# A change to a kernel

A Trainium2 kernel in raw Bass. Each change is traced through the code before it is run; then its result is given, and at the end why.

## The inputs

From the reference program:

~~~python
D_MODEL = 1024
BATCH = 1
SEQ = 128
DEPTH = 2
DEC_BATCH = 1
DEC_SEQ = 512
PAST_LEN = 128
GRID_W = 64
N_MIXERS = 2
N_RET_LAYERS = (DEPTH + 1) // 2
N_MLA_LAYERS = DEPTH // 2
RET_HEADS = 4
RET_DK = D_MODEL // RET_HEADS
RET_DV = 2 * RET_DK
RET_QK_WIDTH = RET_HEADS * RET_DK
RET_V_WIDTH = RET_HEADS * RET_DV
RET_CHUNK = 128
MLA_HEADS = 8
MLA_NOPE = 128
MLA_ROPE = 64
MLA_V = 128
MLA_Q_LORA = 384
MLA_KV_LORA = 256
ROPE_BASE = 10000.0
Q_BLOCK = 128
N_EXPERTS = 16
EC_CAPACITY_FACTOR = 2
EXPERT_FF = 1024
NORM_EPS = 1e-6
kernel_name = "hybrid_retention_mla_ec_diffusion_step"
~~~

The reference program's inputs, by name, type and shape:

~~~text
x_prompt: float32 [1, 128, 1024]
x_sample: float32 [1, 512, 1024]
state_ret_fwd: float32 [1, 1, 4, 256, 512]
state_ret_bwd: float32 [1, 1, 4, 256, 512]
cache_mla_ckv: float32 [1, 1, 128, 256]
cache_mla_krope: float32 [1, 1, 128, 64]
c: float32 [1, 1024]
c_ctx: float32 [1024]
ada_w: float32 [2, 1024, 6144]
ada_b: float32 [2, 6144]
norm_pre: float32 [2, 2, 1024]
norm_post: float32 [2, 2, 1024]
ret_w_in: float32 [1, 1024, 6144]
ret_decay_fwd: float32 [1, 4]
ret_decay_bwd: float32 [1, 4]
ret_w_out: float32 [1, 2048, 1024]
mla_w_in: float32 [1, 1024, 704]
mla_q_norm: float32 [1, 384]
mla_kv_norm: float32 [1, 256]
mla_w_q_b: float32 [1, 384, 1536]
mla_w_kv_b: float32 [1, 256, 2048]
mla_w_out: float32 [1, 1024, 1024]
moe_w_router: float32 [2, 1024, 16]
moe_w_gate: float32 [2, 16, 1024, 1024]
moe_w_up: float32 [2, 16, 1024, 1024]
moe_w_down: float32 [2, 16, 1024, 1024]
~~~

## The kernel

This version passes the check below. Parts that the changes do not touch are left out, as marked.

~~~python
from contextlib import ExitStack
import concourse.bass as bass
# ... lines 3 to 8 stand in the diff
P = 128
D = 1024
KD = D // P
NLAT = 4
NT = 5
LAT = NLAT * P
TOK = NT * P
# ... lines 16 to 18 left out
HALF = 512
SLOT = 4096
HEADS = 4
DK, DV = 256, 512
NE = 16
PAIRS = NE // 2
CAP = 64
CAPP = 16
ROWS = CAP + CAPP
MH = 8
QL, KVL, ROPE = 384, 256, 64
# ... lines 30 to 32 left out
UP, DOWN = 8, 4
PART = UNIT // 2
UNITS = NE * (UP + DOWN)
RAWS, SPLITS = 4, 6
AHEAD = SPLITS - 1
EPS = 1e-6
ATT_SCALE = float((128 + ROPE) ** -0.5)
class Chain:
    def __init__(self, eng, sem):
        self.eng, self.sem, self.base, self.n = eng, sem, 0, 0
    def link(self, ins):
        self.n += 1
        ins.then_inc(self.sem, 1)
        self.eng.wait_ge(self.sem, self.base + self.n)
    def enter(self, i, first, per):
        self.saved, self.per, self.turns_n = self.n, per, 0
        self.base, self.n = (i - first) * per + self.saved, 0
    def leave(self, turns):
        assert self.n == self.per, (self.n, self.per)
        self.base, self.n = 0, self.saved + turns * self.per
def trunk(nc, a, o, STAGE=9):
    ctx = ExitStack()
    with ctx:
        def sb(name, shape, stack=None, dt=F32):
            return (stack or ctx).enter_context(nc.sbuf_tensor(name, shape, dt))
        def sem(name):
            return ctx.enter_context(nc.semaphore(name))
# ... lines 60 to 64 left out
        B1 = sb("B1", [P, NT, D])
        B2 = sb("B2", [P, KD * TOK])
        GATE = sb("GATE", [P, 2, D])
        IDENT = sb("IDENT", [P, P])
        ONES = sb("ONES", [P, P])
        ADA = sb("ADA", [P, DEPTH, 6, KD, 2])
# ... lines 71 to 80 stand in the diff
        with ExitStack() as heads_memory:
            sb("OTHERS", [P, 6 * SLOT + 7552], heads_memory)
            ADA_LO = sb("ADA_LO", [P, 2, HALF], heads_memory, F32R)
        with ExitStack() as mixture_memory:
            RAW_W = sb("RAW_W", [P, RAWS, UNIT], mixture_memory)
            W_HI = sb("W_HI", [P, SPLITS, PART], mixture_memory, F32R)
            W_LO = sb("W_LO", [P, SPLITS, PART], mixture_memory, F32R)
            XET_HI = sb("XET_HI", [P, 2, KD, ROWS], mixture_memory, F32R)
# ... lines 89 to 96 stand in the diff
        HT = B2[:].rearrange("p (k t) -> p k t", k=KD)
        YB2 = B2[:].rearrange("p (t d) -> p t d", t=NT)
        ps = ctx.enter_context(nc.psum_tensor("ps", [P, 8, HALF], F32))
# ... lines 100 to 106 stand in the diff
        NHALF = small(NT)
# ... lines 108 to 114 stand in the diff
        def carve(tensor, width):
            at = [0]
            def take(*shape):
                n = 1
                for s in shape:
                    n *= s
                at[0] += n
                assert at[0] <= width, (at[0], width)
                view = tensor[:, at[0] - n:at[0]]
                if len(shape) == 2:
                    return view.rearrange("p (a b) -> p a b", a=shape[0])
                if len(shape) == 3:
                    return view.rearrange("p (a b c) -> p a b c", a=shape[0], b=shape[1])
                if len(shape) == 4:
                    return view.rearrange("p (a b c e) -> p a b c e", a=shape[0], b=shape[1], c=shape[2])
                return view
            return take
        take = carve(REGION, 8960)
        RAW = take(3, P)
        AROW = take(2, HALF)
        take = carve(REGION, 7552)
        STATE = take(2, HALF)
        QT, KT = take(2, TOK), take(2, TOK)
# ... lines 138 to 143 left out
        take = carve(WLAST, 2 * SLOT)
# ... lines 145 to 151 left out
        take = carve(HEADS_BUF[:], 2 * D)
        QX = take(2, 2, 2, P)
        YN = take(2, HALF)
        DTMP = QX.rearrange("p a b c e -> p (a b c e)")[:, 0:896]
# ... lines 156 to 171 stand in the diff
        KNT = take(2, NK * P)
        QNT = take(2, TOK)
        VP = take(D)
# ... lines 175 to 177 left out
        CKC = take(KVL)
# ... lines 179 to 184 left out
        take = carve(WLAST, 2 * SLOT)
        LATN = take(NT, WIN)
# ... lines 187 to 196 left out
        const_ready = sem("const_ready")
# ... lines 198 to 206 left out
        nt_ss, nt_rstd, nt_xn, nt_tr = sem("nt_ss"), sem("nt_rstd"), sem("nt_xn"), sem("nt_tr")
# ... lines 208 to 212 left out
        lu_ready, lg_ready, te_ready, dec_ready = sem("lu_ready"), sem("lg_ready"), sem("te_ready"), sem("dec_ready")
# ... lines 214 to 223 left out
        MA = {n: sem("att_" + n) for n in MLAN}
        def act_copy(out, in_, scale=1.0):
            return nc.scalar.activation(out, in_, ACT.Copy, scale=scale)
        NPRE, NPOST, COND, QN, KVN = 0, 32, 64, 80, 83
        COLS = 85
        def norm_col(kind, layer, sub):
            at = (NPRE if kind == "pre" else NPOST) + (layer * 2 + sub) * KD
            return NCOL[:, at:at + KD]
        def scale_col(layer, sub, k, c):
# ... lines 233 to 243 stand in the diff
        def first_part(p, first):
            base, place = first_unit(p, first)
            return 2 * base, 2 * place
        def turn_units(p, first):
            up = lambda e: [(e, w, q) for q in range(4) for w in range(2)]
            down = lambda e: [(e, 2, q) for q in range(4)]
# ... lines 250 to 259 stand in the diff
            return step * h + at
        ada_w = a["ada_w"].rearrange("l (k p) n -> l p k n", p=P)
        ret_in = a["ret_w_in"][0].rearrange("(k p) n -> p k n", p=P)
# ... lines 263 to 273 left out
        def _(sp):
# ... lines 275 to 291 left out
            def ada_loads(h, first):
                for t in range(NT):
                    for j in range(4):
# ... lines 295 to 298 left out
                        src = ada_w[layer, :, 2 * j:2 * j + 2, bass.ds(ada2_chunk(h, t) * HALF, HALF)]
# ... lines 300 to 319 left out
            sp.wait_ge(ada2_used, 40 * HEADS)
            sp.dma_start(X[:, 0:3, :], a["x_sample"][0, 0:3 * P, :].rearrange("(t p) d -> p t d", p=P)).then_inc(x_back, 16)
            sp.wait_ge(yt_mm, NT * HEADS)
            sp.dma_start(X[:, 3, :], a["x_sample"][0, 3 * P:4 * P, :]).then_inc(x_in, 16)
            sp.dma_start(X[:, NLAT, :], a["x_prompt"][0]).then_inc(x_in, 16)
            def mix_load(layer, base, place, i, unit, fresh):
                e, w, q = unit
                if not fresh:
                    sp.wait_ge(MS_["lo"], 2 * (layer * UNITS + base + i - RAWS + 1))
# ... lines 329 to 341 stand in the diff
                    mix_turn(layer, p, False)
                for q in range(4):
                    mix_load(layer, 24 * PAIRS - 4, 20, q, (NE - 1, 2, q), False)
            def mla_loads():
                sp.wait_ge(MS_["lo"], 2 * UNITS)
# ... lines 347 to 349 left out
                sp.wait_ge(MS_["used"], 2 * UNITS)
# ... lines 351 to 375 left out
            for t in range(NT):
                sp.wait_ge(x_ready, NT * (n_x - 1) + t + 1)
                dst = o["y_sample"][0, t * P:(t + 1) * P, :] if t < NLAT else o["y_prompt"][0]
                sp.dma_start(dst, X[:, t, :]).then_inc(stored, 16)
            sp.wait_ge(stored, 16 * NT)
        @block.gpsimd
        def _(pool):
            chain = Chain(pool, pool_chain)
            chain.link(nc.gpsimd.memset(IDENT[:], 0.0))
            nc.gpsimd.affine_select(out=IDENT[:], in_=IDENT[:], compare_op=ALU.not_equal, fill=1.0,
                                    base=0, pattern=[[-1, P]], channel_multiplier=1).then_inc(const_ready, 1)
            nc.gpsimd.memset(ONES[:], 1.0).then_inc(const_ready, 1)
# ... lines 388 to 394 stand in the diff
            pool.wait_ge(ada_mm, ADA_FIRST)
            nc.gpsimd.iota(DIFF, [[1, 896]], base=-384, channel_multiplier=-1, **kw).then_inc(const_ready, 1)
            def rstd(t, source, needs, ss, ms, out, ready):
# ... lines 398 to 425 left out
                norm_rstd(1, t - 3)
            def mix_pool(layer):
                pool.wait_ge(MS_["lg_mm"], layer + 1)
# ... lines 429 to 434 stand in the diff
                        norm_rstd(2, t - 2)
            if STAGE >= 2:
                mix_pool(0)
# ... lines 438 to 448 left out
        def _(act):
# ... lines 450 to 503 left out
            def ret_head(h, first, last):
# ... lines 505 to 540 left out
                for j in range(4):
# ... lines 542 to 546 left out
                    dst = o[("state_fwd", "state_bwd")[j // 2]].rearrange("a b h (m p) e -> (a b h) m p e", p=P)
# ... lines 548 to 558 left out
            for j in range(4):
                act.wait_ge(st_out[j], 16 * HEADS)
            def mix_act(layer):
# ... lines 562 to 568 stand in the diff
                    for i in range(lo, hi):
                        unit = (place + i) // 2
                        act.wait_ge(raw_in[unit % RAWS], 16 * (UNITS // RAWS * layer + unit // RAWS + 1) + 2 * (base - place))
                        if place + i >= SPLITS:
                            act.wait_ge(MS_["used"], b["used"] + base + i - SPLITS + 1)
                        at = i % 2 * PART
                        act_copy(W_HI[:, (place + i) % SPLITS], RAW_W[:, unit % RAWS, at:at + PART]).then_inc(MS_["hi"], 1)
                def sil(e, done):
                    act.wait_ge(MS_["used"], b["used"] + done)
                    nc.scalar.activation(HID[0:ROWS, :].rearrange("p (a n) -> p a n", a=2), ps[0:ROWS, 0:2, :], ACT.Silu).then_inc(MS_["sil"], 1)
                def hidden(e, done):
                    act.wait_ge(MS_["used"], b["used"] + done)
# ... lines 581 to 604 stand in the diff
                    base, place = first_part(p, first)
                    up_a, down_b, up_b, down_a = turn_parts(first)
                    at = AHEAD
                    def split_until(done):
# ... lines 609 to 614 stand in the diff
                        split_until(up_a + 2)
                        split_tokens(p + 1, 0, base + up_a)
# ... lines 617 to 625 stand in the diff
                        split_until(up_b + 2)
# ... lines 627 to 641 stand in the diff
                    if not layer:
                        norm_squares(n + 1, t - 2, x_ready, NT * n + t - 1)
                act.wait_ge(x_ready, NT * (n + 1))
            def mla_act():
                norm_act(2, 1, 0)
                for t in range(NT):
                    act.wait_ge(MA["lat_mm"], t + 1)
                    b = 2 * (t % 2)
                    act_copy(LATN[:, t, :], ps[:, b:b + 2, :].rearrange("p a n -> p (a n)")[:, 0:WIN]).then_inc(MA["lat_ev"], 1)
                    act.wait_ge(MA["lat_ev"], t + 1)
                    nc.scalar.activation(B1[:, t, 0:QL], LATN[:, t, 0:QL], ACT.Square, accum_out=LSS[:, t:t + 1]).then_inc(MA["lat_ss"], 1)
                    nc.scalar.activation(B1[:, t, QL:QL + KVL], LATN[:, t, QL:QL + KVL], ACT.Square, accum_out=LSS[:, NT + t:NT + t + 1]).then_inc(MA["lat_ss"], 1)
                gates_act(2)
                for kt in range(NK):
                    act.wait_ge(MA["kv_tr"], kt + 1)
                    for c in range(2):
                        dst, src = KVT[:, c, kt * P:(kt + 1) * P], ps[:, 6 + kt % 2, c * P:(c + 1) * P]
# ... lines 659 to 667 left out
                for kt in range(NK):
                    for half in range(2):
                        act.wait_ge(MA["vv_mm"], 2 * kt + half + 1)
                        dst = B1[:, kt, half * HALF:(half + 1) * HALF] if kt < NT else VP[:, half * HALF:(half + 1) * HALF]
# ... lines 672 to 718 left out
        def _(dve):
# ... lines 720 to 753 left out
                return V_.tensor_tensor(g, g, norm_col("post", layer, sub).unsqueeze(2).to_broadcast([P, KD, 2]), ALU.mult)
# ... lines 755 to 805 left out
            def ret_head(h, first, final):
# ... lines 807 to 836 left out
                for t in range(NT + 1):
# ... lines 838 to 850 left out
                    if t >= 1:
                        u = t - 1
                        dve.wait_ge(rsy_ready, NT * h + u + 1)
                        for half in range(2):
                            dve.wait_ge(out_mm, 2 * NT * h + 2 * u + half + 1)
                            dst = B1[:, u, half * HALF:(half + 1) * HALF]
# ... lines 857 to 881 left out
            def mix_dve(layer):
# ... lines 883 to 886 left out
                dve.wait_ge(MS_["lgt"], b["lgt"] + 1)
                chain.link(V_.tensor_reduce(MX, logits, AX, ALU.max))
                V_.tensor_tensor(LGS, logits, MX.unsqueeze(2).to_broadcast([P, NT, NE]), ALU.subtract).then_inc(MS_["lgs"], 1)
                dve.wait_ge(MS_["ex"], b["ex"] + 1)
                chain.link(V_.tensor_reduce(RC, LGS, AX, ALU.add))
                chain.link(V_.reciprocal(RC, RC))
                V_.tensor_tensor(AFF, LGS, RC.unsqueeze(2).to_broadcast([P, NT, NE]), ALU.mult).then_inc(MS_["aff"], 1)
# ... lines 894 to 913 stand in the diff
                        slot, at = (place + i) % SPLITS, i % 2 * PART
                        V_.tensor_tensor(W_LO[:, slot], RAW_W[:, (place + i) // 2 % RAWS, at:at + PART],
                                         W_HI[:, slot].bitcast(F32), ALU.subtract).then_inc(MS_["lo"], 1)
                def rest_of(out, src, hi):
                    return V_.tensor_tensor(out, src, hi.bitcast(F32), ALU.subtract)
                def hidden_lo(e):
                    for half in range(2):
# ... lines 921 to 957 stand in the diff
                    V_.tensor_tensor(hid, hid, ps[0:ROWS, 2:4, :], ALU.mult).then_inc(MS_["h"], 1)
                def accumulate(pair, tiles):
                    for t in tiles:
                        for half in range(2):
# ... lines 962 to 973 stand in the diff
                dve.wait_ge(MS_["zero"], b["zero"] + 1)
                def turn(p, first, last):
                    base, place = first_part(p, first)
                    up_a, down_b, up_b, down_a = turn_parts(first)
                    at = AHEAD
                    def split_until(done):
# ... lines 980 to 993 stand in the diff
                        split_until(up_a + 3)
                        split_tokens(p + 1, 0)
# ... lines 996 to 1004 stand in the diff
                    split_until(up_b)
                    hidden(2 * p + 1)
                    if not last:
                        split_until(up_b + 3)
# ... lines 1009 to 1026 stand in the diff
                    if not layer:
                        normalise(n + 1, t - 2)
                dve.wait_ge(x_ready, NT * (n + 1))
# ... lines 1030 to 1103 left out
        def _(pe):
            T = nc.tensor
            def mm(out, lhsT, rhs, first, last):
                return T.matmul(out, lhsT, rhs, start=first, stop=last)
            def tr(out, in_, n=P):
                return T.transpose(out, in_, IDENT[0:n, 0:n])
# ... lines 1110 to 1261 left out
            pe.wait_ge(out_acc, 2 * NT * HEADS)
            norm_pe(1)
            pe.wait_ge(st_ev, 4 * HEADS)
            def mix_pe(layer):
                b = {n: layer * v for n, v in per_layer.items()}
                pe.wait_ge(wr_in, 16 * (layer + 1))
                for k in range(KD):
                    mm(ps[0:NE, 0, :], WR[:, k, :], HT[:, k, 0:LAT], k == 0, k == KD - 1)
                for k in range(KD):
                    last = mm(ps[0:NE, 1, 0:P], WR[:, k, :], HT[:, k, LAT:TOK], k == 0, k == KD - 1)
# ... lines 1272 to 1297 stand in the diff
                    for i, (x, w) in enumerate(((0, W_HI), (0, W_LO), (1, W_HI))):
                        for half in range(2):
                            last = mm(ps[0:ROWS, out + half, :], tokens[x][:, k, :], w[:, slot, half * HALF:(half + 1) * HALF],
                                      k == 0 and i == 0, k == KD - 1 and i == 2)
                    last.then_inc(MS_["used"], 1)
                def up(n, place, par, lo, hi):
                    tokens = (XET_HI[:, par], XET_LO[:, par])
                    for i in range(lo, hi):
                        part(n + i, place + i, 2 * (i // 2 % 2), tokens, i // 4 * 2 + i % 2)
# ... lines 1307 to 1309 left out
                def hidden_tr(e):
                    pe.wait_ge(MS_["h"], b["h"] + e + 1)
                    for c in range(KD):
# ... lines 1313 to 1376 stand in the diff
                    pe.wait_ge(MS_["t_lo"], b["t_lo"] + 4 * p + 2)
                    if not first:
                        pe.wait_ge(MS_["y_lo"], b["y_lo"] + 2 * p)
                    down(base + up_b, place + up_b, 0, 4)
                    if not first:
                        pe.wait_ge(MS_["c_ev"], b["c_ev"] + 10 * p)
# ... lines 1383 to 1386 left out
                    turn(p, False, False)
                turn(PAIRS - 1, False, True)
                base, place = first_part(PAIRS, False)
# ... lines 1390 to 1396 stand in the diff
                combine(PAIRS - 1, range(NT))
            def mla_pe():
                pe.wait_ge(gate_ev, 8)
# ... lines 1400 to 1421 left out
                for kt in range(NK):
                    if kt >= 2:
                        pe.wait_ge(MA["kv_ev"], kt - 1)
                    for c in range(2):
                        src = CKC[:, c * P:(c + 1) * P] if kt == 0 else LATN[:, kt - 1, QL + c * P:QL + (c + 1) * P]
# ... lines 1427 to 1536 left out
    grid, half = 64, ROPE // 2
# ... lines 1538 to 1561 left out
~~~

## The check

Each version is built for the chip and then run in the instruction-level simulator with its race detector on. The run must end, and the outputs must be finite and agree with the reference within bounds. A version can fail by a data race, a semaphore race, a deadlock, NaN or inf, wrong values, a read of memory that it has not written, or a refusal by the build. The simulator fills memory that was never written with NaN and refuses most reads of bytes that still belong to an earlier tile.

## Change 1, to the kernel above

~~~diff
--- before.py
+++ after.py
@@ -3,6 +3,7 @@
 from concourse import mybir
 F32 = mybir.dt.float32
 F32R = mybir.dt.float32r
+U32 = mybir.dt.uint32
 ALU = mybir.AluOpType
 ACT = mybir.ActivationFunctionType
 AX = mybir.AxisListType.X
@@ -71,10 +72,12 @@
         NCOL = sb("NCOL", [P, 88])
         BCOL = sb("BCOL", [P, DEPTH, 48])
         CS = sb("CS", [P, 2, NLAT, ROPE])
-        SLOTNO = sb("SLOTNO", [P, CAP])
         STEP1 = sb("STEP1", [P, LAT])
+        WR = sb("WR", [P, KD, NE])
+        IDX = sb("IDX", [P, ROWS], dt=U32)
+        ROWI = sb("ROWI", [P, PAIRS], dt=U32)
         COND_HL = sb("COND_HL", [P, KD, 4], dt=F32R)
-        SMALL = sb("SMALL", [P, 144])
+        SMALL = sb("SMALL", [P, 145])
         with ExitStack() as mixer_memory:
             W = sb("W", [P, 6, SLOT], mixer_memory)
             REGION = sb("REGION", [P, 8960], mixer_memory)
@@ -89,8 +92,7 @@
             XET_LO = sb("XET_LO", [P, 2, KD, ROWS], mixture_memory, F32R)
             HTE_HI = sb("HTE_HI", [P, KD, ROWS], mixture_memory, F32R)
             HTE_LO = sb("HTE_LO", [P, KD, ROWS], mixture_memory, F32R)
-            CT_HI = sb("CT_HI", [P, NT, P], mixture_memory, F32R)
-            CT_LO = sb("CT_LO", [P, NT, P], mixture_memory, F32R)
+            CT = sb("CT", [P, NT, P], mixture_memory, F32R)
             YE_HI = sb("YE_HI", [P, 2, D], mixture_memory, F32R)
             YE_LO = sb("YE_LO", [P, 2, D], mixture_memory, F32R)
             MIXREG = sb("MIXREG", [P, 3 * TOK], mixture_memory)
@@ -100,7 +102,7 @@
         small_at = [0]
         def small(n):
             small_at[0] += n
-            assert small_at[0] <= 144
+            assert small_at[0] <= 145
             return SMALL[:, small_at[0] - n:small_at[0]]
         SSN, MSN, RSTDN = small(NT), small(NT), small(NT)
         SSU, MSU, RSTDU = small(NT), small(NT), small(NT)
@@ -108,7 +110,7 @@
         LG = small(8)
         NLGB, LGB513 = small(4), small(4)
         LU, LV, LW = small(8), small(8), small(8)
-        TPOS = small(2)
+        TPOS = small(3)
         KDEC = small(2)
         BST, MV, RV, RSY = small(6), small(2 * NT), small(NT), small(NT)
         EPSC, IDLE = small(1), small(1)
@@ -156,16 +158,22 @@
         HID = MIXREG[:, 0:D]
         take = carve(GATE[:].rearrange("p c d -> p (c d)"), 2 * D)
         XET = take(2, KD, ROWS)
-        OH = take(NT, 2, CAP)
-        take = carve(STEP1, LAT)
-        WR = take(KD, NE)
+        OHP = take(NE, CAPP)
         AFF = take(NT, NE)
-        POST = take(NT, NE)
         LGS = take(NT, NE)
         MX = take(NT)
         RC = take(NT)
-        M8 = take(8)
-        WK, SEL, POS = (MIXREG[:, i * TOK:(i + 1) * TOK] for i in range(3))
+        RG = take(2, PAIRS)
+        PRG = take(2, PAIRS)
+        take = carve(MIXREG[:], 3 * TOK)
+        WK, LT = take(TOK), take(TOK)
+        PICK = take(2, ROWS)
+        PM = take(NE, CAPP)
+        take = carve(B1[:].rearrange("p t d -> p (t d)"), NLAT * D)
+        XG = take(D)
+        take(D)
+        XETP = take(KD, NE, CAPP)
+        xn_rows = nc.dram_tensor("xn_rows", [LAT, D], F32).ap()
         take = carve(REGION, 8960)
         KVT = take(2, NK * P)
         KRT = take(NK * P)
@@ -233,11 +241,11 @@
             return ADA[:, layer, 3 * sub + 1, k, c:c + 1]
         def shift_col(layer, sub, k, c):
             return ADA[:, layer, 3 * sub, k, c:c + 1]
-        MIXN = ("lg_mm", "lt_ev", "lgt", "lgs", "ex", "aff", "afft", "pos_tr", "post", "oh", "ohg",
-                "hi", "lo", "used", "xh", "xl", "t_lo", "y_lo", "ct_lo", "sil", "h", "t_mm", "t_ev", "y_ev",
-                "ct_mm", "ct_ev", "c_mm", "c_ev", "x_mm", "xt_ev", "zero")
+        MIXN = ("lg_mm", "lt_ev", "lgt", "lgs", "ex", "aff", "afft", "pick", "pick_tr", "rows", "ohp", "xp_mm", "xp_ev",
+                "hi", "lo", "used", "xh", "xl", "t_lo", "y_lo", "sil", "h", "t_mm", "t_ev", "y_ev",
+                "xg_tr", "xt_ev", "xtp", "ct", "c_mm", "c_ev", "zero")
         MS_ = {n: sem("mix_" + n) for n in MIXN}
-        wr_in = sem("wr_in")
+        wr_in, xn_out, xg_in = sem("wr_in"), sem("xn_out"), sem("xg_in")
         raw_in = [sem(f"raw_in{s}") for s in range(RAWS)]
         def first_unit(p, first):
             return (0, 0) if first else (24 * p - 4, 20)
@@ -250,10 +258,9 @@
             return up(0) + up(1) + down(0) if first else up(2 * p) + down(2 * p - 1) + up(2 * p + 1) + down(2 * p)
         def turn_parts(first):
             return (2 * UP, 2 * UP, 4 * UP, 4 * UP + 2 * DOWN) if first else (2 * UP, 2 * UP + 2 * DOWN, 4 * UP + 2 * DOWN, 4 * UP + 4 * DOWN)
-        per_layer = dict(lg_mm=1, lt_ev=1, lgt=1, lgs=1, ex=1, aff=1, afft=1, pos_tr=1, post=1, oh=PAIRS, ohg=PAIRS,
-                         hi=2 * UNITS, lo=2 * UNITS, used=2 * UNITS, xh=2 * PAIRS, xl=2 * PAIRS, t_lo=2 * NE, y_lo=NE, ct_lo=2 * PAIRS, sil=NE, h=NE, t_mm=2 * NE,
-                         t_ev=2 * NE, y_ev=NE, ct_mm=2 * PAIRS, ct_ev=2 * PAIRS, c_mm=10 * PAIRS,
-                         c_ev=10 * PAIRS, x_mm=3 * PAIRS, xt_ev=3 * PAIRS, zero=1)
+        per_layer = dict(lg_mm=1, lt_ev=1, lgt=1, lgs=1, ex=1, aff=1, afft=1, pick=2, pick_tr=2, rows=1, ohp=1, xp_mm=2, xp_ev=2,
+                         hi=2 * UNITS, lo=2 * UNITS, used=2 * UNITS, xh=2 * PAIRS, xl=2 * PAIRS, t_lo=2 * NE, y_lo=NE, sil=NE, h=NE, t_mm=2 * NE,
+                         t_ev=2 * NE, y_ev=NE, xg_tr=PAIRS, xt_ev=PAIRS, xtp=PAIRS, ct=PAIRS, c_mm=10 * PAIRS, c_ev=10 * PAIRS, zero=1)
         ADA_TILES = [(0, 2, 4), (0, 2, 5), (1, 3, 0), (1, 3, 1), (1, 3, 2)]
         def ada2_chunk(h, t):
             _, step, at = ADA_TILES[t]
@@ -329,13 +336,20 @@
                 src = a[("moe_w_gate", "moe_w_up", "moe_w_down")[w]][layer].rearrange("e (q k p) n -> e q p k n", p=P, k=2)
                 slot = (place + i) % RAWS
                 sp.dma_start(RAW_W[:, slot].rearrange("p (k n) -> p k n", k=2), src[bass.ds(e, 1)][0, q]).then_inc(raw_in[slot], 16)
+            def store_rows(layer):
+                for t in range(NLAT):
+                    sp.wait_ge(nt_xn, NT * (2 * layer + 1) + t + 1)
+                    sp.dma_start(xn_rows[t * P:(t + 1) * P, :], B1[:, t, :]).then_inc(xn_out, 16)
             def mix_turn(layer, p, first):
                 base, place = first_unit(p, first)
                 for i, unit in enumerate(turn_units(p, first)):
+                    if first and i == RAWS:
+                        store_rows(layer)
                     mix_load(layer, base, place, i, unit, first and i < RAWS)
             def mix_all(layer):
-                sp.wait_ge(*((MS_["lg_mm"], layer) if layer else (dec_ready, 5 * HEADS)))
-                sp.dma_start(WR, a["moe_w_router"][layer].rearrange("(k p) e -> p k e", p=P)).then_inc(wr_in, 16)
+                if layer:
+                    sp.wait_ge(MS_["lg_mm"], layer)
+                sp.dma_start(WR[:], a["moe_w_router"][layer].rearrange("(k p) e -> p k e", p=P)).then_inc(wr_in, 16)
                 sp.wait_ge(*((MA["mo_mm"], 2 * NT) if layer else (v_mm, NT * HEADS)))
                 mix_turn(layer, 0, True)
                 with sp.Fori(1, PAIRS) as p:
@@ -388,7 +402,7 @@
             nc.gpsimd.memset(EPSC, EPS).then_inc(const_ready, 1)
             nc.gpsimd.memset(NHALF, -0.5).then_inc(const_ready, 1)
             kw = dict(allow_small_or_imprecise_dtypes=True)
-            nc.gpsimd.iota(SLOTNO[:], [[1, CAP]], base=1, channel_multiplier=0, **kw).then_inc(const_ready, 1)
+            nc.gpsimd.iota(TPOS[:, 2:3], [[1, 1]], base=1, channel_multiplier=1, **kw).then_inc(const_ready, 1)
             nc.gpsimd.iota(STEP1[:], [[1, LAT]], base=1, channel_multiplier=0, **kw).then_inc(const_ready, 1)
             nc.gpsimd.iota(TPOS[:, 0:1], [[1, 1]], base=P - 1, channel_multiplier=-1, **kw).then_inc(const_ready, 1)
             nc.gpsimd.iota(TPOS[:, 1:2], [[1, 1]], base=0, channel_multiplier=1, **kw).then_inc(const_ready, 1)
@@ -429,6 +443,36 @@
                 nc.gpsimd.memset(YB2, 0.0)
                 nc.gpsimd.memset(YE_HI[:, 1].bitcast(F32), 0.0)
                 nc.gpsimd.memset(YE_LO[:, 1].bitcast(F32), 0.0).then_inc(MS_["zero"], 1)
+                b = {n: layer * v for n, v in per_layer.items()}
+                def fetch_rows(pair):
+                    if pair:
+                        pool.wait_ge(MS_["xg_tr"], b["xg_tr"] + pair)
+                    nc.gpsimd.indirect_dma_start(out=XG, out_offset=None, in_=xn_rows,
+                                                 in_offset=bass.IndirectOffsetOnAxis(ap=ROWI[:, pair:pair + 1], axis=0)).then_inc(xg_in, 16)
+                def prompt_columns(pair):
+                    if pair:
+                        pool.wait_ge(MS_["xl"], b["xl"] + 2 * pair)
+                    for e in range(2):
+                        last = nc.gpsimd.tensor_copy(XET[:, e, :, CAP:ROWS], XETP[:, :, 2 * pair + e, :])
+                    last.then_inc(MS_["xtp"], 1)
+                def combine_rows(pair):
+                    if pair:
+                        pool.wait_ge(MS_["c_mm"], b["c_mm"] + 10 * pair)
+                    nc.gpsimd.tensor_scalar(CT[:, 0:NLAT, :].rearrange("p t n -> p (t n)"), STEP1[:], RG[:, 0, pair:pair + 1], None, ALU.is_equal)
+                    nc.gpsimd.tensor_scalar(CT[:, NLAT, :], STEP1[:, 0:P], PRG[:, 0, pair:pair + 1], None, ALU.is_equal).then_inc(MS_["ct"], 1)
+                pool.wait_ge(MS_["rows"], b["rows"] + 1)
+                pool.wait_ge(xn_out, 16 * NLAT * (layer + 1))
+                fetch_rows(0)
+                pool.wait_ge(MS_["xp_ev"], b["xp_ev"] + 2)
+                prompt_columns(0)
+                fetch_rows(1)
+                prompt_columns(1)
+                for pair in range(PAIRS):
+                    if pair + 2 < PAIRS:
+                        fetch_rows(pair + 2)
+                    combine_rows(pair)
+                    if pair + 2 < PAIRS:
+                        prompt_columns(pair + 2)
                 for t in range(NT + 2):
                     update_rstd(2 * layer + 1, t)
                     if not layer:
@@ -562,7 +606,7 @@
                 b = {n: layer * v for n, v in per_layer.items()}
                 norm_act(2 * layer + 1, layer, 1)
                 act.wait_ge(MS_["lg_mm"], b["lg_mm"] + 1)
-                act_copy(SEL[0:NE], ps[0:NE, 0:2, :].rearrange("p a n -> p (a n)")[:, 0:TOK]).then_inc(MS_["lt_ev"], 1)
+                act_copy(LT[0:NE], ps[0:NE, 0:2, :].rearrange("p a n -> p (a n)")[:, 0:TOK]).then_inc(MS_["lt_ev"], 1)
                 act.wait_ge(MS_["lgs"], b["lgs"] + 1)
                 nc.scalar.activation(LGS, LGS, ACT.Exp).then_inc(MS_["ex"], 1)
                 def split_hi(base, place, lo, hi):
@@ -581,24 +625,34 @@
                     for half in range(2):
                         act.wait_ge(MS_["t_mm"], b["t_mm"] + 2 * e + half + 1)
                         act_copy(HTE_HI[:, 4 * half:4 * half + 4, :], ps[:, 6 + half, 0:4 * ROWS].rearrange("p (c r) -> p c r", c=4)).then_inc(MS_["t_ev"], 1)
-                def expert_out(odd, done):
+                def expert_out(pair, odd, done):
                     act.wait_ge(MS_["used"], b["used"] + done)
                     at = 64 * odd
-                    act_copy(YE_HI[at:at + CAP, 0, :].rearrange("p (a n) -> p a n", a=2), ps[0:CAP, 4:6, :])
-                    act_copy(YE_HI[at:at + CAPP, 1, :].rearrange("p (a n) -> p a n", a=2), ps[CAP:ROWS, 4:6, :]).then_inc(MS_["y_ev"], 1)
+                    act_copy(YE_HI[at:at + CAP, 0, :].rearrange("p (a n) -> p a n", a=2), ps[0:CAP, 4:6, :], RG[at:at + CAP, 1, bass.ds(pair, 1)])
+                    act_copy(YE_HI[at:at + CAPP, 1, :].rearrange("p (a n) -> p a n", a=2), ps[CAP:ROWS, 4:6, :],
+                             PRG[at:at + CAPP, 1, bass.ds(pair, 1)]).then_inc(MS_["y_ev"], 1)
+                def modulated(pair):
+                    act.wait_ge(MS_["xg_tr"], b["xg_tr"] + pair + 1)
+                    act.wait_ge(MS_["xl"], b["xl"] + 2 * pair)
+                    for k in range(KD):
+                        src = ps[:, 6 + k // 4, k % 4 * P:(k % 4 + 1) * P].rearrange("p (e r) -> p e r", e=2)
+                        last = nc.scalar.activation(XET[:, :, k, 0:CAP], src, ACT.Identity, scale=scale_col(layer, 1, k, 0), bias=shift_col(layer, 1, k, 0))
+                    last.then_inc(MS_["xt_ev"], 1)
+                def prompt_modulated():
+                    act.wait_ge(MS_["xp_mm"], b["xp_mm"] + 2)
+                    for k in range(4, KD):
+                        src = ps[:, k // 2 - 2, k % 2 * 256:(k % 2 + 1) * 256].rearrange("p (e r) -> p e r", e=NE)
+                        last = nc.scalar.activation(XETP[:, k], src, ACT.Identity, scale=scale_col(layer, 1, k, 1), bias=shift_col(layer, 1, k, 1))
+                    last.then_inc(MS_["xp_ev"], 1)
                 def split_tokens(pair, odd, done):
-                    act.wait_ge(MS_["xt_ev"], b["xt_ev"] + 3 * (pair + 1))
+                    act.wait_ge(MS_["xt_ev"], b["xt_ev"] + pair + 1)
+                    act.wait_ge(MS_["xtp"], b["xtp"] + pair + 1)
                     if done is not None:
                         act.wait_ge(MS_["used"], b["used"] + done)
                     act_copy(XET_HI[:, odd], XET[:, odd]).then_inc(MS_["xh"], 1)
-                def combine_rows(pair):
-                    for half in range(2):
-                        act.wait_ge(MS_["ct_mm"], b["ct_mm"] + 2 * pair + half + 1)
-                        if half == 0:
-                            act_copy(CT_HI[:, 0:4, :], ps[:, 6, :].rearrange("p (t n) -> p t n", t=4)).then_inc(MS_["ct_ev"], 1)
-                        else:
-                            act_copy(CT_HI[:, 4, :], ps[:, 7, 0:P]).then_inc(MS_["ct_ev"], 1)
                 split_hi(0, 0, 0, AHEAD)
+                prompt_modulated()
+                modulated(0)
                 split_tokens(0, 0, None)
                 split_tokens(0, 1, None)
                 def turn(p, first, last):
@@ -609,6 +663,9 @@
                         nonlocal at
                         split_hi(base, place, at, done + AHEAD)
                         at = done + AHEAD
+                    if not last:
+                        split_until(6)
+                        modulated(p + 1)
                     split_until(up_a)
                     sil(2 * p, base + up_a)
                     if not last:
@@ -617,9 +674,7 @@
                     split_until(down_b + 4 * first)
                     hidden(2 * p, base + down_b)
                     if not first:
-                        expert_out(1, base + down_b)
-                        split_until(down_b + 5)
-                        combine_rows(p - 1)
+                        expert_out(p - 1, 1, base + down_b)
                     split_until(up_b)
                     sil(2 * p + 1, base + up_b)
                     if not last:
@@ -627,15 +682,14 @@
                         split_tokens(p + 1, 1, base + up_b)
                     split_until(down_a)
                     hidden(2 * p + 1, base + down_a)
-                    expert_out(0, base + down_a)
+                    expert_out(p, 0, base + down_a)
                 turn(0, True, False)
                 with act.Fori(1, PAIRS - 1) as p:
                     turn(p, False, False)
                 turn(PAIRS - 1, False, True)
                 split_hi(*first_part(PAIRS, False), AHEAD, 2 * DOWN)
-                combine_rows(PAIRS - 1)
                 gates_act(2 * layer + 1)
-                expert_out(1, 2 * UNITS)
+                expert_out(PAIRS - 1, 1, 2 * UNITS)
                 n = 2 * layer + 1
                 for t in range(NT + 2):
                     update_squares(n, t, YB2, B1[:, t % NT, :], MS_["c_ev"], b["c_ev"] + 10 * (PAIRS - 1) + 2 * (t + 1))
@@ -894,20 +948,27 @@
                 dve.wait_ge(MS_["afft"], b["afft"] + 1)
                 V_.tensor_copy(WK[0:NE, 0:LAT], ps[0:NE, 1, :])
                 chain.link(V_.tensor_copy(WK[0:NE, LAT:TOK], ps[0:NE, 2, 0:P]))
-                for lo, hi, cap in ((0, LAT, CAP), (LAT, TOK, CAPP)):
-                    for _ in range(cap // 8):
-                        chain.link(V_.max(M8[0:NE], WK[0:NE, lo:hi]))
-                        chain.link(V_.match_replace(WK[0:NE, lo:hi], M8[0:NE], WK[0:NE, lo:hi], -1.0))
-                chain.link(V_.tensor_scalar(SEL[0:NE], WK[0:NE], 0.0, None, ALU.is_lt))
-                V_.tensor_tensor_scan(POS[0:NE, 0:LAT], SEL[0:NE, 0:LAT], SEL[0:NE, 0:LAT], 0.0, ALU.add, ALU.max)
-                chain.link(V_.tensor_tensor_scan(POS[0:NE, LAT:TOK], SEL[0:NE, LAT:TOK], SEL[0:NE, LAT:TOK], 0.0, ALU.add, ALU.max))
-                V_.tensor_tensor(POS[0:NE], POS[0:NE], SEL[0:NE], ALU.mult).then_inc(MS_["aff"], 1)
-                dve.wait_ge(MS_["pos_tr"], b["pos_tr"] + 1)
-                V_.tensor_copy(POST, ps[:, 3, 0:NT * NE].rearrange("p (t e) -> p t e", t=NT)).then_inc(MS_["post"], 1)
-                dve.wait_ge(MS_["post"], b["post"] + 1)
-                def one_hot(out, pair):
-                    return V_.tensor_tensor(out, SLOTNO[:].unsqueeze(1).unsqueeze(1).to_broadcast([P, NT, 2, CAP]),
-                                            POST[:, :, bass.ds(2 * pair, 2)].unsqueeze(3).to_broadcast([P, NT, 2, CAP]), ALU.is_equal)
+                V_.memset(PRG, 0.0)
+                for lo, hi, cap, at in ((0, LAT, CAP, 0), (LAT, TOK, CAPP, CAP)):
+                    for r in range(at, at + cap, 8):
+                        best = PICK[0:NE, 1, r:r + 8]
+                        chain.link(V_.max(best, WK[0:NE, lo:hi]))
+                        V_.max_index(IDX[0:NE, r:r + 8], best, WK[0:NE, lo:hi])
+                        chain.link(V_.match_replace(WK[0:NE, lo:hi], best, WK[0:NE, lo:hi], -1.0))
+                V_.tensor_scalar(PICK[0:NE, 0, :], IDX[0:NE], 1.0, None, ALU.add).then_inc(MS_["pick"], 1)
+                dve.wait_ge(MS_["pick"], b["pick"] + 1)
+                V_.tensor_tensor(PM[0:NE], IDENT[0:NE, 0:NE].unsqueeze(2).to_broadcast([NE, NE, CAPP]),
+                                 PICK[0:NE, 0, CAP:ROWS].unsqueeze(1).to_broadcast([NE, NE, CAPP]), ALU.mult).then_inc(MS_["pick"], 1)
+                dve.wait_ge(MS_["pick_tr"], b["pick_tr"] + 1)
+                for odd in range(2):
+                    at = 64 * odd
+                    of = lambda lo, hi: ps[lo:hi, 3, 0:2 * NE].rearrange("p (w q o) -> p w q o", w=2, o=2)[:, :, :, odd]
+                    V_.tensor_copy(PRG[at:at + CAPP], of(CAP, ROWS))
+                    last = V_.tensor_copy(RG[at:at + CAP], of(0, CAP))
+                chain.link(last)
+                V_.tensor_scalar(ROWI[:], RG[:, 0, :], -1.0, None, ALU.add).then_inc(MS_["rows"], 1)
+                dve.wait_ge(MS_["pick_tr"], b["pick_tr"] + 2)
+                V_.tensor_scalar(OHP.rearrange("p e r -> p (e r)"), ps[:, 2, 0:NE * CAPP], TPOS[:, 2:3], None, ALU.is_equal).then_inc(MS_["ohp"], 1)
                 def split_lo(base, place, lo, hi):
                     for i in range(lo, hi):
                         dve.wait_ge(MS_["hi"], b["hi"] + base + i + 1)
@@ -921,37 +982,25 @@
                         dve.wait_ge(MS_["t_ev"], b["t_ev"] + 2 * e + half + 1)
                         rest_of(HTE_LO[:, 4 * half:4 * half + 4, :], ps[:, 6 + half, 0:4 * ROWS].rearrange("p (c r) -> p c r", c=4),
                                 HTE_HI[:, 4 * half:4 * half + 4, :]).then_inc(MS_["t_lo"], 1)
-                def expert_out_lo(e, odd):
-                    dve.wait_ge(MS_["y_ev"], b["y_ev"] + e + 1)
+                def expert_out_lo(pair, odd):
+                    dve.wait_ge(MS_["y_ev"], b["y_ev"] + 2 * pair + odd + 1)
                     at = 64 * odd
                     v = lambda y: y.rearrange("p (a n) -> p a n", a=2)
-                    rest_of(v(YE_LO[at:at + CAP, 0, :]), ps[0:CAP, 4:6, :], v(YE_HI[at:at + CAP, 0, :]))
-                    rest_of(v(YE_LO[at:at + CAPP, 1, :]), ps[CAP:ROWS, 4:6, :], v(YE_HI[at:at + CAPP, 1, :])).then_inc(MS_["y_lo"], 1)
-                def combine_lo(pair):
-                    dve.wait_ge(MS_["ct_ev"], b["ct_ev"] + 2 * (pair + 1))
-                    rest_of(CT_LO[:, 0:4, :], ps[:, 6, :].rearrange("p (t n) -> p t n", t=4), CT_HI[:, 0:4, :]).then_inc(MS_["ct_lo"], 1)
-                    rest_of(CT_LO[:, 4, :], ps[:, 7, 0:P], CT_HI[:, 4, :]).then_inc(MS_["ct_lo"], 1)
+                    for lo, hi, u, gates in ((0, CAP, 0, RG), (CAP, ROWS, 1, PRG)):
+                        to = slice(at, at + hi - lo)
+                        last = V_.scalar_tensor_tensor(v(YE_LO[to, u, :]), ps[lo:hi, 4:6, :], gates[to, 1, bass.ds(pair, 1)],
+                                                       v(YE_HI[to, u, :].bitcast(F32)), ALU.mult, ALU.subtract)
+                    last.then_inc(MS_["y_lo"], 1)
                 def split_tokens(pair, odd):
                     dve.wait_ge(MS_["xh"], b["xh"] + 2 * pair + odd + 1)
                     rest_of(XET_LO[:, odd], XET[:, odd], XET_HI[:, odd]).then_inc(MS_["xl"], 1)
-                def gather_rows(pair):
-                    one_hot(OH, pair).then_inc(MS_["oh"], 1)
-                def gated_rows(pair):
-                    chain.link(one_hot(OH, pair))
-                    V_.tensor_tensor(OH, OH, AFF[:, :, bass.ds(2 * pair, 2)].unsqueeze(3).to_broadcast([P, NT, 2, CAP]),
-                                     ALU.mult).then_inc(MS_["ohg"], 1)
-                def modulated(pair, step):
-                    dve.wait_ge(MS_["x_mm"], b["x_mm"] + 3 * pair + step + 1)
-                    u = step // 2
-                    for k in ((0, 1, 2, 3), (4, 5, 6, 7), range(KD))[step]:
-                        if u == 0:
-                            src = ps[:, 6 + k // 4, k % 4 * P:(k % 4 + 1) * P].rearrange("p (e r) -> p e r", e=2)
-                            dst = XET[:, :, k, 0:CAP]
-                        else:
-                            src = ps[:, 6, 2 * CAPP * k:2 * CAPP * (k + 1)].rearrange("p (e r) -> p e r", e=2)
-                            dst = XET[:, :, k, CAP:ROWS]
-                        last = V_.tensor_scalar(dst, src, scale_col(layer, 1, k, u), shift_col(layer, 1, k, u), ALU.mult, ALU.add)
-                    last.then_inc(MS_["xt_ev"], 1)
+                def prompt_modulated():
+                    dve.wait_ge(MS_["xp_mm"], b["xp_mm"] + 1)
+                    dve.wait_ge(xn_out, 16 * NLAT * (layer + 1))
+                    for k in range(4):
+                        src = ps[:, 4 + k // 2, k % 2 * 256:(k % 2 + 1) * 256].rearrange("p (e r) -> p e r", e=NE)
+                        last = V_.tensor_scalar(XETP[:, k], src, scale_col(layer, 1, k, 1), shift_col(layer, 1, k, 1), ALU.mult, ALU.add)
+                    last.then_inc(MS_["xp_ev"], 1)
                 def hidden(e):
                     dve.wait_ge(MS_["sil"], b["sil"] + e + 1)
                     hid = HID[0:ROWS, :].rearrange("p (a n) -> p a n", a=2)
@@ -962,12 +1011,9 @@
                             dve.wait_ge(MS_["c_mm"], b["c_mm"] + 10 * pair + 2 * t + half + 1)
                             dst = YB2[:, t, half * HALF:(half + 1) * HALF]
                             V_.tensor_tensor(dst, ps[:, 6 + half, :], dst, ALU.add).then_inc(MS_["c_ev"], 1)
-                gather_rows(0)
                 split_lo(0, 0, 0, 2)
-                for step in range(3):
-                    modulated(0, step)
-                    if step < 2:
-                        split_lo(0, 0, 2 + step, 3 + step)
+                prompt_modulated()
+                split_lo(0, 0, 2, 4)
                 split_tokens(0, 0)
                 split_lo(0, 0, 4, AHEAD)
                 split_tokens(0, 1)
@@ -980,14 +1026,6 @@
                         nonlocal at
                         split_lo(base, place, at, done + AHEAD)
                         at = done + AHEAD
-                    if not last:
-                        gather_rows(p + 1)
-                        for step in range(3):
-                            split_until(4 * step + 5)
-                            modulated(p + 1, step)
-                    if not first:
-                        split_until(up_a - 2)
-                        gated_rows(p - 1)
                     split_until(up_a)
                     hidden(2 * p)
                     if not last:
@@ -996,9 +1034,7 @@
                     split_until(down_b + 4 * first)
                     hidden_lo(2 * p)
                     if not first:
-                        expert_out_lo(2 * p - 1, 1)
-                        split_until(down_b + 5)
-                        combine_lo(p - 1)
+                        expert_out_lo(p - 1, 1)
                         for t in range(NT):
                             split_until(min(down_b + 9 + 2 * t, up_b))
                             accumulate(p - 1, (t,))
@@ -1009,18 +1045,14 @@
                         split_tokens(p + 1, 1)
                     split_until(down_a)
                     hidden_lo(2 * p + 1)
-                    expert_out_lo(2 * p, 0)
+                    expert_out_lo(p, 0)
                 turn(0, True, False)
                 with dve.Fori(1, PAIRS - 1) as p:
-                    chain.enter(p, 1, 1)
                     turn(p, False, False)
-                chain.leave(PAIRS - 2)
                 turn(PAIRS - 1, False, True)
-                gated_rows(PAIRS - 1)
                 split_lo(*first_part(PAIRS, False), AHEAD, 2 * DOWN)
-                combine_lo(PAIRS - 1)
                 gates_dve(n, layer, 1, HID.rearrange("p (j n) -> p j n", j=2))
-                expert_out_lo(NE - 1, 1)
+                expert_out_lo(PAIRS - 1, 1)
                 accumulate(PAIRS - 1, range(NT))
                 for t in range(NT + 2):
                     update(n, t, YB2)
@@ -1272,26 +1304,28 @@
                 last.then_inc(MS_["lg_mm"], 1)
                 pe.wait_ge(MS_["lt_ev"], b["lt_ev"] + 1)
                 for t in range(NT):
-                    last = tr(ps[:, 3, t * NE:(t + 1) * NE], SEL[0:NE, t * P:(t + 1) * P], NE)
+                    last = tr(ps[:, 3, t * NE:(t + 1) * NE], LT[0:NE, t * P:(t + 1) * P], NE)
                 last.then_inc(MS_["lgt"], 1)
                 pe.wait_ge(MS_["aff"], 2 * b["aff"] + 1)
                 for t in range(NT):
                     last = tr(ps[0:NE, 1 + t // 4, (t % 4) * P:(t % 4 + 1) * P], AFF[:, t, :])
                 last.then_inc(MS_["afft"], 1)
-                pe.wait_ge(MS_["aff"], 2 * b["aff"] + 2)
-                for t in range(NT):
-                    last = tr(ps[:, 3, t * NE:(t + 1) * NE], POS[0:NE, t * P:(t + 1) * P], NE)
-                last.then_inc(MS_["pos_tr"], 1)
-                def gather(pair, step):
-                    for k in ((0, 1, 2, 3), (4, 5, 6, 7), range(KD))[step]:
-                        if step < 2:
-                            for t in range(NLAT):
-                                last = mm(ps[:, 6 + k // 4, k % 4 * P:(k % 4 + 1) * P], B1[:, t, k * P:(k + 1) * P],
-                                          OH[:, t].rearrange("p e r -> p (e r)"), t == 0, t == NLAT - 1)
-                        else:
-                            last = mm(ps[:, 6, 2 * CAPP * k:2 * CAPP * (k + 1)], B1[:, NLAT, k * P:(k + 1) * P],
-                                      OH[:, NLAT, :, 0:CAPP], True, True)
-                    last.then_inc(MS_["x_mm"], 1)
+                pe.wait_ge(MS_["pick"], b["pick"] + 1)
+                for w in range(2):
+                    last = tr(ps[0:ROWS, 3, w * NE:(w + 1) * NE], PICK[0:NE, w, :], NE)
+                last.then_inc(MS_["pick_tr"], 1)
+                pe.wait_ge(MS_["pick"], b["pick"] + 2)
+                mm(ps[:, 2, 0:NE * CAPP], ONES[0:NE, :], PM[0:NE].rearrange("p e r -> p (e r)"), True, True).then_inc(MS_["pick_tr"], 1)
+                def prompt_rows(ks):
+                    for k in ks:
+                        bank = 4 + k // 2 if k < 4 else k // 2 - 2
+                        last = mm(ps[:, bank, k % 2 * 256:(k % 2 + 1) * 256], B1[:, NLAT, k * P:(k + 1) * P], OHP.rearrange("p e r -> p (e r)"), True, True)
+                    last.then_inc(MS_["xp_mm"], 1)
+                def gather(pair):
+                    pe.wait_ge(xg_in, 16 * PAIRS * layer + 16 + 16 * pair)
+                    for k in range(KD):
+                        last = tr(ps[:, 6 + k // 4, k % 4 * P:(k % 4 + 1) * P], XG[:, k * P:(k + 1) * P])
+                    last.then_inc(MS_["xg_tr"], 1)
                 def part(n, place, out, tokens, k):
                     pe.wait_ge(MS_["lo"], b["lo"] + n + 1)
                     slot = place % SPLITS
@@ -1313,64 +1347,52 @@
                         last = tr(ps[:, 6 + c // 4, (c % 4) * ROWS:(c % 4 + 1) * ROWS], HID[0:ROWS, c * P:(c + 1) * P], ROWS)
                         if c % 4 == 3:
                             last.then_inc(MS_["t_mm"], 1)
-                def combine_tr(pair):
-                    pe.wait_ge(MS_["ohg"], b["ohg"] + pair + 1)
-                    for t in range(NT):
-                        last = tr(ps[:, 6 + t // 4, (t % 4) * P:(t % 4 + 1) * P], OH[:, t].rearrange("p e r -> p (e r)"))
-                        if t >= 3:
-                            last.then_inc(MS_["ct_mm"], 1)
                 def combine(pair, tiles):
                     if tiles[0] == 0:
-                        pe.wait_ge(MS_["ct_lo"], b["ct_lo"] + 2 * (pair + 1))
+                        pe.wait_ge(MS_["ct"], b["ct"] + pair + 1)
                         pe.wait_ge(MS_["y_lo"], b["y_lo"] + 2 * (pair + 1))
                     for t in tiles:
                         for half in range(2):
                             if t >= 1:
                                 pe.wait_ge(MS_["c_ev"], b["c_ev"] + 10 * pair + 2 * t + half - 1)
-                            for i, (c, y) in enumerate(((CT_HI, YE_HI), (CT_HI, YE_LO), (CT_LO, YE_HI))):
-                                last = mm(ps[:, 6 + half, :], c[:, t, :], y[:, t // NLAT, half * HALF:(half + 1) * HALF], i == 0, i == 2)
+                            for i, y in enumerate((YE_HI, YE_LO)):
+                                last = mm(ps[:, 6 + half, :], CT[:, t, :], y[:, t // NLAT, half * HALF:(half + 1) * HALF], i == 0, i == 1)
                             last.then_inc(MS_["c_mm"], 1)
-                pe.wait_ge(MS_["oh"], b["oh"] + 1)
-                gather(0, 0)
-                gather(0, 1)
-                pe.wait_ge(MS_["xt_ev"], b["xt_ev"] + 1)
-                gather(0, 2)
+                pe.wait_ge(MS_["ohp"], b["ohp"] + 1)
+                prompt_rows(range(0, 4))
+                prompt_rows(range(4, KD))
+                gather(0)
+                pe.wait_ge(MS_["xp_ev"], b["xp_ev"] + 2)
                 def turn(p, first, last):
                     base, place = first_part(p, first)
                     up_a, down_b, up_b, down_a = turn_parts(first)
                     if not first:
                         pe.wait_ge(MS_["h"], b["h"] + 2 * p)
                     pe.wait_ge(MS_["xl"], b["xl"] + 2 * p + 1)
-                    for step in range(4):
-                        up(base, place, 0, 4 * step, 4 * step + 4)
-                        if not last and step < 3:
-                            if step == 0:
-                                pe.wait_ge(MS_["oh"], b["oh"] + p + 2)
-                                if not first:
-                                    pe.wait_ge(MS_["t_lo"], b["t_lo"] + 4 * p)
-                            if step == 2:
-                                pe.wait_ge(MS_["xt_ev"], b["xt_ev"] + 3 * (p + 1) + 1)
-                            gather(p + 1, step)
+                    up(base, place, 0, 0, 4)
+                    if not last:
+                        if not first:
+                            pe.wait_ge(MS_["t_lo"], b["t_lo"] + 4 * p)
+                        gather(p + 1)
+                    up(base, place, 0, 4, 2 * UP)
                     if not first:
                         pe.wait_ge(MS_["t_lo"], b["t_lo"] + 4 * p)
                         pe.wait_ge(MS_["y_lo"], b["y_lo"] + 2 * p - 1)
                         down(base + up_a, place + up_a, 0, 4)
                         if not last:
-                            pe.wait_ge(MS_["xt_ev"], b["xt_ev"] + 3 * (p + 2))
+                            pe.wait_ge(MS_["xt_ev"], b["xt_ev"] + p + 2)
                         hidden_tr(2 * p)
                         down(base + up_a, place + up_a, 4, 2 * DOWN)
                     pe.wait_ge(MS_["h"], b["h"] + 2 * p + 1)
                     pe.wait_ge(MS_["xl"], b["xl"] + 2 * p + 2)
                     up(base + down_b, place + down_b, 1, 0, 4)
                     if first:
-                        pe.wait_ge(MS_["xt_ev"], b["xt_ev"] + 3 * (p + 2))
+                        pe.wait_ge(MS_["xt_ev"], b["xt_ev"] + p + 2)
                         hidden_tr(2 * p)
                         up(base + down_b, place + down_b, 1, 4, 16)
                     else:
                         pe.wait_ge(MS_["t_lo"], b["t_lo"] + 4 * p + 2)
-                        up(base + down_b, place + down_b, 1, 4, 5)
-                        combine_tr(p - 1)
-                        up(base + down_b, place + down_b, 1, 5, 8)
+                        up(base + down_b, place + down_b, 1, 4, 8)
                         for t in range(NT):
                             combine(p - 1, (t,))
                             up(base + down_b, place + down_b, 1, 8 + 2 * t, min(10 + 2 * t, 2 * UP))
@@ -1390,7 +1412,6 @@
                 pe.wait_ge(MS_["t_lo"], b["t_lo"] + 2 * NE)
                 pe.wait_ge(MS_["y_lo"], b["y_lo"] + NE - 1)
                 down(base, place, 0, 4)
-                combine_tr(PAIRS - 1)
                 for j in range(4):
                     down(base, place, 4 + j, 5 + j)
                     gates_pe(2 * layer + 1, HID.rearrange("p (j n) -> p j n", j=2), (j,))
~~~

### Trace

1. The diff, in order:
- Adds `U32`.
- Drops `SLOTNO`. `WR`, `IDX` and `ROWI` become own tensors. `SMALL` grows by 1.
- One `CT` replaces `CT_HI` and `CT_LO`. `TPOS` has 3 columns.
- The `GATE` carve now holds `XET`, `OHP`, `AFF`, `LGS`, `MX`, `RC`, `RG`, `PRG`. `MIXREG` holds `WK`, `LT`, `PICK`, `PM`. B1 tiles 0 to 3 hold `XG`, a gap and `XETP`. DRAM gains `xn_rows`.
- New semaphores include `xn_out`, `xg_in`, `pick`, `pick_tr`, `rows`, `ohp`, `xp_mm`, `xp_ev`, `xg_tr`, `xtp`, `ct`.
- SP stores normalised rows with `store_rows`.
- Pool gains indirect fetches, prompt columns and one-hot combine rows.
- ACT gains `modulated`, `prompt_modulated` and gate-scaled `expert_out`.
- DVE picks with `max`, `max_index`, `match_replace`; `expert_out_lo` multiplies by gates.
- PE transposes picks (bank 3), broadcasts (bank 2), gathers prompt rows (banks 4, 5, 0, 1), and transposes `XG` (banks 6, 7).

2. Do the carves fit? `XET` is 2·8·80 = 1280 floats and `OHP` is 16·16 = 256, giving 1536. `AFF` and `LGS` add 160 (1696), `MX` and `RC` add 10 (1706), `RG` and `PRG` add 32 (1738), inside 2048. `MIXREG` takes 640 + 640 + 160 + 256 = 1696 of 1920. B1 takes 1024 + 1024 + 8·16·16 = 4096 of 4·1024. All three fit. `SMALL` gains exactly the one column that `TPOS` gains.

3. Picks: is any pick value read before it lands? Each `max` and `match_replace` goes through `chain.link`. `max_index` has no increment, but the linked `match_replace` after it on DVE, an in-order queue, finishes later, and the chain waits on that. `pick` reaches 1, then PE transposes `PICK`; `PM` follows a wait on `pick`, and PE takes count 2 before the matmul into bank 2. `ROWI` covers all 128 rows, since `RG[at:at+CAP]` is copied at 0 and at 64. `PRG` is zeroed first, so the partitions that no expert fills hold 0 and never equal `STEP1`, which starts at 1. This part holds.

4. DRAM rows: are the indirect reads ordered after the stores? Pool executes `pool.wait_ge(xn_out, 16 * NLAT * (layer + 1))`, 64 in layer 0, the full count of four stores. The Trainium skill's DMA page says that only the full count means that all data landed. `XG`, B1 tile 0, is written by a fetch after that wait, so the store of tile 0 has finished reading.

5. B1 tiles 2 and 3: `XETP` starts at float 2·1024. With 256 floats per k, `XETP[:, 0:4]` is tile 2 and `XETP[:, 4:8]` is tile 3. Both are sources of `sp.dma_start(xn_rows[t * P:(t + 1) * P, :], B1[:, t, :])`. Who waits for those reads before overwriting? DVE's `prompt_modulated` has `dve.wait_ge(xn_out, 16 * NLAT * (layer + 1))` and writes k 0 to 3. ACT's `prompt_modulated` writes `XETP[:, k]` for k 4 to 7, tile 3, after only `act.wait_ge(MS_["xp_mm"], b["xp_mm"] + 2)`.

6. Could `xp_mm` reaching 2 imply `xn_out` at 64? PE increments it in `prompt_rows(range(4, KD))`, and before that waits for `ohp` = 1. DVE posts `ohp` before its own `prompt_modulated`, hence before its `xn_out` wait. PE waits for `xp_ev` only after both `prompt_rows` calls and `gather(0)`. So that chain carries no store completion.

7. Could ACT's earlier waits carry it? `split_hi(0, 0, 0, AHEAD)` covers parts 0 to 4, units 0 to 2, and waits on `raw_in` of slots 0 to 2. SP calls `store_rows` at `i == RAWS`, after units 0 to 3, so those three loads were issued before the stores and say nothing about them. ACT also waited on `lg_mm` and `lgs`, which PE and DVE post before either has waited on `xn_out`. `xn_out` is a new semaphore, and its only printed waits are Pool's and DVE's. The store may be held up behind four weight loads on the SP queue. ACT's write of tile 3 is therefore not ordered against the DMA read of tile 3: a write after read race, in layer 0.

8. Turns: does the new ring of waits close? Turn 0: PE runs parts 0 to 3, then `gather(1)` on `xg_in` = 32, which `fetch_rows(1)` raises after `xg_tr` = 1. ACT's `split_until(6)` reaches part 10, needing `used` ≥ 5, which PE posts in part 4, after the gather and without ACT's `modulated`. Then `modulated(1)` takes `xg_tr` = 2. Pool's loop trip 0 fetches pair 2 at `xg_tr` = 2, builds `CT` for pair 0, and copies prompt columns at `xl` = 4. Trip 1 needs `c_mm` = 10, from `combine(0)` in turn 1, whose parts need `xtp` for pair 2 only, already posted. Trip 7 waits for `c_mm` = 70, from pair 6 in turn 7. No cycle appears here.

9. Layer tail: `RG` and `PRG` lie in `GATE` at floats 1706 to 1737. ACT runs `gates_act(2 * layer + 1)` and then `expert_out(PAIRS - 1, 1, 2 * UNITS)`, which reads `RG[..., 1, ...]`. DVE likewise runs `gates_dve(...)` before `expert_out_lo(PAIRS - 1, 1)`. Before the change nothing after `gates_act` read the `GATE` carve: `OH` had been consumed in `combine_rows`. The bodies of the gates helpers are left out. If they fill `GATE`, as its name suggests, the last odd expert would be scaled by overwritten gates. That is a second danger, not proven here.

10. Operand legality: in `scalar_tensor_tensor` one tensor is PSUM, and the SBUF scalar and the SBUF tensor both start at `at`, so the quadrants agree. Pool touches only SBUF and DRAM. The banks written by PE are read by ACT or DVE only after a semaphore.

11. Forecast: the earliest fault in program order, and one that rests on printed lines only, is the unordered pair on B1 tile 3: SP's store reading it and ACT's `XETP[:, 4:8]` writing it. No value need be wrong in the run, as the top-k picking leaves the DMA plenty of time, but nothing orders the two, and a race detector should name it. The `GATE` reuse at the tail is the next candidate, and would show as a race or as wrong values.

Verdict before the run: it fails with a data race (chance of passing: 9 in 100).

### Result

The version failed with a data race.

~~~text
RaceCondition: Single-core race (core 0)
WRITE(B1) without proper synchronization with prior op READ(B1) that updates xn_out to 64, but this WRITE only waited on xn_out >= 0. The prior op is SDMA packets on HWDGE queue of SP (qSPDynamicHW) engines 0,1,2,3,4,5,6,7,8,9,10,11,12,13,14,15 (#136 on engine 0).
Prior Instruction I-365 :  SP DMACopy wait:S[nt_xn]>=9 out=[dt.float32@xn_rows_set+393216:[[1024, 128], [1, 1024]]] in=[dt.float32@B1_set+3072:[[5120, 128], [1, 1024]]] queue=qSPDynamicHW mode=Copy oob_is_err=True cce_op=AluOpType.bypass single_packet=False ant_dge_precooked=True  update:S[xn_out]+=16
Current Instruction I-2292 : ACT Activation wait:S[mix_xp_mm]>=2 out=[dt.float32@B1_set+3072:[[5120, 128], [1, 256]]] in=[dt.float32@ps_set:[[4096, 128], [1, 256]], dt.float32@ADA_set+57:[[192, 128], [1, 1]], dt.float32@ADA_set+73:[[192, 128], [1, 1]], 0] func=ActivationFunctionType.Identity 
~~~

## Trying a fix

Steps 5 to 7 found this: I-365, the tile 3 store raising `xn_out` to 64, against ACT's I-2292 at B1+3072. ACT needs DVE's `xn_out` wait. Also mended: step 9's likely gate overwrite, and PE's layer 1 wait for `aff` = 3, now only 2.

~~~diff
--- before.py
+++ after.py
@@ -164,8 +164,8 @@
         MX = take(NT)
         RC = take(NT)
+        take = carve(MIXREG[:], 3 * TOK)
+        WK, LT = take(TOK), take(TOK)
         RG = take(2, PAIRS)
         PRG = take(2, PAIRS)
-        take = carve(MIXREG[:], 3 * TOK)
-        WK, LT = take(TOK), take(TOK)
         PICK = take(2, ROWS)
         PM = take(NE, CAPP)
@@ -641,4 +641,5 @@
                 def prompt_modulated():
                     act.wait_ge(MS_["xp_mm"], b["xp_mm"] + 2)
+                    act.wait_ge(xn_out, 16 * NLAT * (layer + 1))
                     for k in range(4, KD):
                         src = ps[:, k // 2 - 2, k % 2 * 256:(k % 2 + 1) * 256].rearrange("p (e r) -> p e r", e=NE)
@@ -1307,5 +1308,5 @@
                     last = tr(ps[:, 3, t * NE:(t + 1) * NE], LT[0:NE, t * P:(t + 1) * P], NE)
                 last.then_inc(MS_["lgt"], 1)
-                pe.wait_ge(MS_["aff"], 2 * b["aff"] + 1)
+                pe.wait_ge(MS_["aff"], b["aff"] + 1)
                 for t in range(NT):
                     last = tr(ps[0:NE, 1 + t // 4, (t % 4) * P:(t % 4 + 1) * P], AFF[:, t, :])
~~~

ACT now writes tile 3 only after all four stores; SP needs nothing from that write to issue them, so no cycle arises. `RG` and `PRG` sit at MIXREG floats 1280 to 1311, past `HID`'s 1024, and the carve ends at 1728 of 1920. One `aff` increment per layer now meets waits of 1 and 2. The risk is left-out lines: reuse of MIXREG's memory by the next mixer, or another race that the first one hid. Passing is more likely than not. Chance of passing: 73 in 100.

The patched version passed the check.

The pass confirms that the added `xn_out` wait cures the race; the patched version was not run on a chip. ACT gives up doing its half of the prompt columns while stores are still landing; `modulated(0)` already came after them, since it waits for `xg_tr`, which follows Pool's fetch after its own `xn_out` wait. The `aff` hunk follows from printed counts. The move of `RG` and `PRG` rests on a guess at left-out gates helpers; no run tested either hunk alone. The change keeps its design.

## Why change 1 failed

The rule comes from the message and the Trainium skill's DMA page: of a DMA's completion count only the full value shows that the DMA has finished, so a compute instruction that overwrites the DMA's source has to be ordered after that completion. The kernel before the change had neither the store nor `XETP`, so this pair of accesses did not exist there. A chip is exposed too: a late store would put modulated prompt columns into `xn_rows` (not run).

The trace in hindsight. The forecast was right, and steps 5 to 7 decided it. Step 9 is false in "`OH` had been consumed in `combine_rows`": PE's `combine_tr` read `OH`, while `combine_rows` copied PSUM into `CT_HI`. Its doubt about `GATE` rests on left-out helpers and stays likely; the patched version avoids it, with `RG` and `PRG` in MIXREG above `HID`.

The trace missed a later fault that the printed counts show: PE's wait for `aff` asks for 3 in layer 1, where DVE's posts reach 2 in all, so PE would hang there (not run alone). Step 8 followed turns only and did not recount the waits before them.

To carry over. When a change makes a buffer the source of an asynchronous store and also reuses its bytes, check that every compute engine's write to those bytes is ordered after the store's completion, for example by its own wait on the full count or through another engine's, and not just the write of one of the two engines that share the work. When an increment per layer is removed, recount the surviving waits for the second layer.
